# A change to a kernel

A Trainium2 kernel in raw Bass. Each change is traced through the code before it is run; then its result is given, and at the end why.

## The inputs

From the reference program:

~~~python
D_MODEL = 1024
BATCH = 1
SEQ = 256
DEPTH = 2
HEAD_DIM = 64
GDN_HEADS = 6
RET_HEADS = 4
MLSTM_HEADS = 6
GDN_WIDTH = GDN_HEADS * HEAD_DIM
RET_WIDTH = RET_HEADS * HEAD_DIM
MLSTM_WIDTH = MLSTM_HEADS * HEAD_DIM
D_MIX = GDN_WIDTH + RET_WIDTH + MLSTM_WIDTH
CONV_WIDTH = 4
CHUNK = 64
ROPE_BASE = 10000.0
N_GROUPS = 4
EXPERTS_PER_GROUP = 8
N_EXPERTS = N_GROUPS * EXPERTS_PER_GROUP
TOP_K = 2
D_EXPERT = D_MODEL // 4
EPS = 1e-6
IN_SPLITS = (3 * GDN_WIDTH, GDN_WIDTH, GDN_HEADS, GDN_HEADS,
             RET_WIDTH, RET_WIDTH, RET_WIDTH, RET_WIDTH,
             2 * MLSTM_WIDTH, MLSTM_WIDTH, MLSTM_WIDTH, MLSTM_HEADS, MLSTM_HEADS)
D_IN_PROJ = sum(IN_SPLITS)
kernel_name = 'hymba_style_gdn_retention_mlstm_hmoe'
_drawn_inputs = setup_inputs
def setup_inputs(seed: int = 0) -> dict:
    key = jax.random.key(seed)
    ks = jax.random.split(key, 24)
    f32 = jnp.float32
    L = DEPTH
    def normal(k, shape, scale):
        return scale * jax.random.normal(k, shape, f32)
    def gain(k, shape):
        return 1.0 + 0.02 * jax.random.normal(k, shape, f32)
    a_init = jax.random.uniform(ks[4], (L, GDN_HEADS), f32, 1.0, 16.0)
    dt = jnp.exp(jax.random.uniform(ks[5], (L, GDN_HEADS), f32, math.log(1e-3), math.log(1e-1)))
    dt_bias = dt + jnp.log(-jnp.expm1(-dt))
    f_bias = jnp.linspace(3.0, 6.0, MLSTM_HEADS, dtype=f32)[None, :] + normal(ks[10], (L, MLSTM_HEADS), 0.1)
    return {
        'x': normal(ks[0], (BATCH, SEQ, D_MODEL), 1.0),
        'norm_mix': gain(ks[1], (L, D_MODEL)),
        'w_in': normal(ks[2], (L, D_MODEL, D_IN_PROJ), D_MODEL ** -0.5),
        'gdn_conv': normal(ks[3], (L, CONV_WIDTH, 3 * GDN_WIDTH), CONV_WIDTH ** -0.5),
        'gdn_a_log': jnp.log(a_init),
        'gdn_dt_bias': dt_bias,
        'gdn_norm': gain(ks[6], (L, GDN_WIDTH)),
        'ret_norm': gain(ks[7], (L, RET_WIDTH)),
        'mlstm_conv': normal(ks[8], (L, CONV_WIDTH, 2 * MLSTM_WIDTH), CONV_WIDTH ** -0.5),
        'mlstm_i_bias': normal(ks[9], (L, MLSTM_HEADS), 0.1),
        'mlstm_f_bias': f_bias,
        'mlstm_norm': gain(ks[11], (L, MLSTM_WIDTH)),
        'w_out': normal(ks[12], (L, D_MIX, D_MODEL), D_MIX ** -0.5),
        'norm_ffn': gain(ks[13], (L, D_MODEL)),
        'router_group': normal(ks[14], (L, D_MODEL, N_GROUPS), D_MODEL ** -0.5),
        'router_expert': normal(ks[15], (L, D_MODEL, N_EXPERTS), D_MODEL ** -0.5),
        'router_bias': normal(ks[16], (L, N_EXPERTS), 0.01),
        'expert_gate': normal(ks[17], (L, N_EXPERTS, D_MODEL, D_EXPERT), D_MODEL ** -0.5),
        'expert_up': normal(ks[18], (L, N_EXPERTS, D_MODEL, D_EXPERT), D_MODEL ** -0.5),
        'expert_down': normal(ks[19], (L, N_EXPERTS, D_EXPERT, D_MODEL), D_EXPERT ** -0.5),
        'norm_final': gain(ks[20], (D_MODEL,)),
    }
def setup_inputs(seed=0):
    import zlib
    import numpy as np
    out = dict(_drawn_inputs(seed))
    spreads = {}
    factors = {'ret_norm': 4.353,
     'mlstm_i_bias': 64.0,
     'norm_final': 25.769,
     'gdn_norm': 8.326,
     'mlstm_norm': 3.984,
     'router_bias': 3.616,
     'norm_ffn': 2.793}
    for name, (base, spread) in spreads.items():
        noise = np.random.default_rng([zlib.crc32(name.encode()), seed]).standard_normal(out[name].shape)
        drawn = base * np.exp(spread * noise) if base else spread * noise
        out[name] = __import__('jax').numpy.asarray(drawn.astype(out[name].dtype))
    for name, factor in factors.items():
        out[name] = (out[name] * factor).astype(out[name].dtype)
    return out
~~~

## The kernel

This version passes the check below. Parts that the changes do not touch are left out, as marked.

~~~python
from contextlib import ExitStack
import math
import concourse.bass as bass
from concourse import mybir
F32 = mybir.dt.float32
BF16 = mybir.dt.bfloat16
U32 = mybir.dt.uint32
I32 = mybir.dt.int32
ALU = mybir.AluOpType
ACT = mybir.ActivationFunctionType
AX_X = mybir.AxisListType.X
P = 128
LAYERS = 2
D = 1024
T = 256
TT = T // P
KD = D // P
HD = 64
GH, RH, MH = 6, 4, 6
GP, RP, MP = GH // 2, RH // 2, MH // 2
MIX = GP + RP + MP
# ... lines 22 to 31 left out
CAP = P // 4
# ... lines 33 to 36 left out
QK_SCALE = HD ** -0.5
GW, RW, MW = GH * HD, RH * HD, MH * HD
# ... lines 39 to 49 left out
PROJ = [(("gdn", s), [(COLS * s, min(COLS, 3 * GW - COLS * s))]) for s in range(5)]
PROJ.insert(1, ("gatesT", [(C_B, 2 * GH), (C_I, 2 * MH)]))
PROJ += [(("gate", 0), [(C_Z, COLS)]), (("gate", 1), [(C_Z + COLS, P)]), (("gate", 2), [(C_RG, RW)]),
         (("gate", 3), [(C_MO, COLS)]), (("gate", 4), [(C_MO + COLS, P)])]
PROJ += [(("rqk", 0), [(C_RQ, COLS)]), (("rqk", 1), [(C_RQ + RW, COLS)])]
PROJ += [(("mv", s), [(C_MV + P * s, P)]) for s in range(2)]
PROJ += [(("mqk", s), [(C_MQ + COLS * s, COLS)]) for s in range(3)]
PROJ += [(("rv", 0), [(C_RV, RW)]), (("mv", 2), [(C_MV + 2 * P, P)])]
# ... lines 58 to 66 left out
LATE = ["before", "headsum"]
CONST = ["cum", "nsuffix"]
LEVELS = [2 ** i for i in range(1, 6)]
HALF = GH * TT * HD
NLVL = P + len(LEVELS) * HD
TRIO = GH // 2
# ... lines 73 to 81 left out
NLATE = len(LATE) * P + 32
NRW = KD * NLOG
# ... lines 84 to 94 left out
def load_plan():
# ... lines 96 to 100 left out
    for _ in range(LAYERS):
        wide = expert_slots(ring)
        turns = {b: [last.get(b)] for b in ring + wide[0:2]}
# ... lines 104 to 109 left out
            gone(wide[m % len(wide)], "moe", turns)
        loads = []
        for b in [ring[i % RING] for i in range(NMIX)] + [wide[m % len(wide)] for m in range(NMOE)]:
            landed[b] = landed.get(b, 0) + 16
            loads.append((b, turns[b].pop(0), landed[b]))
        plan.append((loads, wide[NMOE % len(wide)], last["D"][1], last["Y"][1], mixed))
        ring = sorted(ring, key=lambda b: last[b][1])
# ... lines 117 to 123 stand in the diff
    front += [(("gate", 3), 7), (("A", 0), 1), (("A", 1), 0), (("A", 2), 3), (("gate", 4), 6)]
    inv = []
    for lev in range(1, 7):
        inv += [("W", lev, g) for g in range(2)] + [("X", lev, g) for g in range(2)]
        inv += [("Z", lev, g, j) for g in range(2) for j in range(TT)]
    inv = [(name, (i + 2) % 6) for i, name in enumerate(inv)]
    inv += [(("rqk", 0), 7), (("rqk", 1), 6), (("mv", 0), 7)]
    late = [(("mqk", 0), 2), ("u1", 3), ("t1", 6), (("mqk", 1), 4), ("u2", 5)] + [(("o", p), (3, 1, 0)[p]) for p in range(GP)]
    late += [(("rs", h), (2, 6, 7, 5)[h]) for h in range(RH)] + [(("mqk", 2), 4)] + [(("on", p), (2, 6, 7)[p]) for p in range(GP)]
    late += [(("rv", 0), 3), (("mv", 2), 4), (("o", 3), 5), (("o", 4), 7), (("ms", 0), 6), (("ms", 1), 2), (("on", 3), 0), (("on", 4), 1)]
    late += [(("ms", 2), 3), (("ms", 3), 4), (("ms", 4), 0), (("ms", 5), 1), (("wo", 2), 2), (("o", 5), 6), (("wo", 3), 3), (("o", 6), 7)]
    late += [(("wo", 0), 0), (("o", 7), 5), (("on", 5), 4), (("wo", 1), 1), (("on", 6), 6), (("on", 7), 7)]
    late += [("logits", 4), ("nsum", 6), ("rank", 5)] + [(("xt", i), i) for i in range(4)]
    return front + inv + late
def trunk(nc, x_in, consts, level_masks, params, w_mix, router_w, e_gate, e_up, e_down, gain_final, row_store, out):
    loads, gain_slot, last_use, scratch_free, y_free, last_mix = load_plan()
    bank_of, uses, per_layer = {}, [0] * 8, {}
    for name, b in psum_plan():
        bank_of[name] = (b, uses[b])
        uses[b] += 1
    with ExitStack() as ctx:
        def sb(name, shape, dt=F32):
            return ctx.enter_context(nc.sbuf_tensor(name, shape, dt))
        def sem(name, each_layer=0):
            made = ctx.enter_context(nc.semaphore(name))
            per_layer[made.num] = each_layer
            return made
# ... lines 151 to 161 left out
        kqp = shared[:, o:o + 6 * T].rearrange("p (c a t) -> p c a t", c=GP, a=2)
        o += 6 * T
        kf = shared[:, o:o + 3 * T].rearrange("p (c t) -> p c t", c=GP)
# ... lines 165 to 194 left out
        late = space[:, NRW:NRW + NLATE]
        pars = space[:, NRW + NLATE:NRW + NLATE + LAYERS * NPAR].rearrange("p (l n) -> p l n", l=LAYERS)
        gffn = sb("gffn", [P, LAYERS, KD])
        ones = sb("ones", [P, P])
        epsc = sb("epsc", [P, 1])
# ... lines 200 to 219 left out
        fold = late[:, len(LATE) * P:NLATE]
# ... lines 221 to 226 left out
        def c(name):
            if name in LATE:
                return late[:, LATE.index(name) * P:(LATE.index(name) + 1) * P]
            return kept[:, KEPT.index(name), :] if name in KEPT else cst[:, CONST.index(name), :]
# ... lines 231 to 237 left out
        AE = [shared[:, HALF * i:HALF * (i + 1)] for i in range(3)] + [raw[:, HALF * i:HALF * (i + 1)] for i in range(3)]
        AE = [a.rearrange("p (m t) -> p m t", m=12) for a in AE]
# ... lines 240 to 243 left out
        sqn = xxt[:, 0:6 * T].rearrange("p (c t) -> p c t", c=6)
        rn = xxt[:, 6 * T:12 * T].rearrange("p (c t) -> p c t", c=6)
# ... lines 246 to 254 left out
        rkf = work[:, NKQ:NKQ + 512].rearrange("p (c t) -> p c t", c=RP)
# ... lines 256 to 259 left out
        gsq = late_buf[:, 1280:2048].rearrange("p (c t) -> p c t", c=GP)
        rtmp = kqp[:, 0:RP, 1, :]
        rsq = kq[:, 4096:4608].rearrange("p (c t) -> p c t", c=2)
        rrr = kq[:, 2560:3072].rearrange("p (c t) -> p c t", c=2)
# ... lines 264 to 283 left out
        ps = ctx.enter_context(nc.psum_tensor("ps", [P, 8, 512], F32))
        full = [sem(f"bank_full{b}", uses[b]) for b in range(8)]
        free = [sem(f"bank_free{b}", uses[b]) for b in range(8)]
# ... lines 287 to 299 left out
        gdn_decays_in = [sem(f"gdn_decays_in{p}", 16) for p in range(GP)]
# ... lines 301 to 306 left out
        sq_ready = sem("sq_ready", 3)
# ... lines 308 to 312 left out
        kq_ready = sem("kq_ready", GH)
        vb_ready = sem("vb_ready", 3)
        a_ready = sem("a_ready", 3)
        xt0_ready = sem("xt0_ready", 3)
        xt_ready = sem("xt_ready", 12)
        xe_ready = sem("xe_ready", 12)
        x_ready = sem("x_ready", 12)
        w_ready = sem("w_ready", 12)
# ... lines 321 to 326 stand in the diff
        partner_in = [sem(f"partner_in{a}", 64) for a in range(2)]
        rows_stored = sem("rows_stored", 32)
        decays_in = sem("decays_in", 16 * MH)
        floors_in = sem("floors_in", 16 * MH)
        rq_ready = sem("rq_ready", 2)
        val_ready = sem("val_ready", 3)
        mq_ready = sem("mq_ready", 6)
        gate_ready = sem("gate_ready", 7)
        rdec_ready = sem("rdec_ready", RH)
        p_ready = sem("p_ready", RH + MH)
# ... lines 337 to 350 left out
        sums = sem("sums")
# ... lines 352 to 397 left out
        def upto(l, s, n):
            return l * per_layer[s.num] + n
# ... lines 400 to 405 left out
        def _(sync):
            first = loads[0][0][0]
            for j in range(4):
                sync.dma_start(xT[:, 2 * j:2 * j + 2, :], x_in[:, 2 * j:2 * j + 2, :]).then_inc(x_loaded[j], 16)
                part = slice(j * SLOT // 4, (j + 1) * SLOT // 4)
# ... lines 411 to 418 left out
            for l in range(LAYERS):
# ... lines 420 to 422 left out
                for i in range(1 - l, NMIX):
# ... lines 424 to 436 left out
                    if i == 16:
                        by_pair_row = row_store[l, 2].rearrange("(p r) t -> p r t", r=32)
                        sync.wait_ge(gdn_rows_stored, upto(l, gdn_rows_stored, 16))
                        for p in range(GP):
                            sync.dma_start(KQ[:, 2 * p:2 * p + 2, 1, 0:T],
                                           row_store[l, 2, 32 * p:32 * p + 2, :].unsqueeze(0).to_broadcast([P, 2, T])).then_inc(gdn_decays_in[p], 16)
                        for a in range(2):
                            sync.dma_start(betab[64 * a:64 * a + 64, :, :],
                                           by_pair_row[:, 2 + a, :].unsqueeze(0).to_broadcast([64, GP, T])).then_inc(betas_in, 16)
                    if l == 0 and i == 2:
                        sync.dma_start(late, consts[:, NCONST:NCONST + NLATE]).then_inc(late_in, 16)
                        sync.dma_start(shapes[:, 0:NCONST], consts[:, 0:NCONST]).then_inc(const_in, 16)
                    if l and i == 5:
                        sync.wait_ge(moe_freed, scratch_free[l - 1])
                        sync.dma_start(late, consts[:, NCONST:NCONST + NLATE]).then_inc(late_in, 16)
# ... lines 452 to 454 left out
                for m in range(NMOE):
# ... lines 456 to 463 left out
                    if m == 7:
                        sync.wait_ge(mix_ready, upto(l, mix_ready, GP))
# ... lines 466 to 472 left out
                    src = (e_gate, e_up, e_down)[m % 12 // 4]
                    sync.dma_start(slot[b], src[l, 4 * (m // 12) + m % 4]).then_inc(arrived[b], 16)
# ... lines 475 to 481 left out
        def _(pool):
            pool.memset(ones[:, :], 1.0).then_inc(init_done, 1)
            pool.memset(epsc[:, :], EPS).then_inc(init_done, 1)
# ... lines 485 to 506 left out
        def _(pe):
# ... lines 508 to 511 left out
            def begin(name):
                b, n = bank_of[name]
                if n or l:
                    pe.wait_ge(free[b], upto(l, free[b], n))
                return ps[:, b, :]
            def done(ins, name):
                ins.then_inc(full[bank_of[name][0]], 1)
# ... lines 519 to 525 left out
            def release():
                if held:
                    name = held.pop()
                    b, n = bank_of[name]
                    pe.wait_ge(full[b], upto(l, full[b], n + 1))
                    pe.sem_inc(mix_freed, 2 if name == ("mv", 0) else 1)
            def tile_cm(name, ct, ks=range(KD), ready=None):
                i = SLOT_OF[name]
                if ct == 0 and ks[0] == 0:
                    begin(name)
                    have_slot(i)
                bank = ps[:, bank_of[name][0], ct * T:(ct + 1) * T]
                for k in ks:
                    if ready:
                        ready(k)
                    mm = pe.matmul(bank, slot_w(i)[:, k, ct * P:(ct + 1) * P], hT3[:, k, :], start=(k == 0), stop=(k == KD - 1))
                if ct == WIDTH[name] // P - 1 and ks[-1] == KD - 1:
                    done(mm, name)
                    release()
                    held.append(name)
            def project_cm(name):
                for ct in range(WIDTH[name] // P):
                    tile_cm(name, ct)
            for l in range(LAYERS):
# ... lines 550 to 553 left out
                bank = begin(("gdn", 0))
                if l == 0:
                    for _ in range(WARM):
                        pe.matmul(ps[:, 3, 0:P], ones[:, :], ones[:, :], start=True, stop=True)
                else:
                    have_slot(0)
                def first_tile(ct, ks):
                    for k in ks:
                        if ct == 0 and k % 2 == 0:
                            pe.wait_ge(hU_ready, upto(l, hU_ready, k // 2 + 1))
                        mm = pe.matmul(bank[:, ct * T:(ct + 1) * T], slot_w(0)[:, k, ct * P:(ct + 1) * P], hU[:, k, :],
                                       start=(k == 0 and ct == 0), stop=(k == KD - 1 and ct == 1), skip_group_check=True)
# ... lines 566 to 577 left out
                sq_bank = begin("ssq")
                pe.wait_ge(sq_summed, upto(l, sq_summed, 1))
                done(pe.matmul(sq_bank[:, 0:T], ones[:, :], sq_in[:, 0, :], start=True, stop=True), "ssq")
                done(first_tile(1, range(4 if l else 6, KD)), ("gdn", 0))
                held.append(("gdn", 0))
                tile_cm(("gdn", 1), 0, ready=lambda k: pe.wait_ge(hT_ready, upto(l, hT_ready, k + 1)))
                gbank = begin("gatesT")
                have_slot(1)
                for k in range(KD):
                    part = slice(32 * (k % 4), 32 * (k % 4) + 32)
                    mm = pe.matmul(gbank[part, 0:T], slot_w(1)[:, k, 0:32], hT3[:, k, :], start=(k < 4), stop=(k >= 4),
                                   skip_group_check=True)
                done(mm, "gatesT")
                release()
                held.append("gatesT")
                tile_cm(("gdn", 1), 1)
                gbank = begin("gates")
# ... lines 595 to 600 left out
                done(mm, "gates")
                project_cm(("gdn", 2))
# ... lines 603 to 605 left out
                bank = begin("rows")
                for j in range(TT):
                    o_ = bank[0:96, j * P:(j + 1) * P]
                    pe.matmul(o_, selin[:, 0, j, :], c("cum"), start=True, stop=(j == 0))
                    if j:
                        pe.matmul(o_, selin[:, 2, 0, :], ones[:, :], start=False, stop=True)
                for j in range(TT):
                    mm = pe.matmul(bank[0:96, T + j * P:T + (j + 1) * P], selin[:, 1, j, :], c("ident"), start=True, stop=True)
                done(mm, "rows")
                bank = begin("cols")
                pe.matmul(bank[:, 0:24], c("cum"), dpos[:, :, :].rearrange("p j c -> p (j c)"), start=True, stop=False,
                          skip_group_check=True)
                pe.matmul(bank[:, 18:24], ones[:, :], dpos[:, 0, GH:GH + MH], start=False, stop=True, skip_group_check=True)
                mm = pe.matmul(bank[:, 24:24 + GH], c("nsuffix"), dpos[:, 0, 0:GH], start=True, stop=True)
                done(mm, "cols")
# ... lines 621 to 633 stand in the diff
                    bank = begin(("vt", p))
                    for j in range(TT):
                        mm = pe.transpose(bank[:, j * P:(j + 1) * P], raw3[:, 6 + p, j * P:(j + 1) * P], c("ident"))
                    done(mm, ("vt", p))
                def scores(p):
                    pe.wait_ge(kq_in_ready, upto(l, kq_in_ready, p + 1))
                    for a in range(2):
                        bank = begin(("kq0", 2 * p + a))
                        done(pe.matmul(bank[:, :], kf[half(a), p, 0:P], kqp[half(a), p, :, :], start=True, stop=True),
                             ("kq0", 2 * p + a))
                    for a in range(2):
                        bank = begin(("kq1", 2 * p + a))
                        done(pe.matmul(bank[:, 0:T], kf[half(a), p, P:T], kqp[half(a), p, :, P:T], start=True, stop=True),
                             ("kq1", 2 * p + a))
                def turn_scores(g):
                    bank = begin(("A", g))
# ... lines 650 to 653 left out
                    done(mm, ("A", g))
                tile_cm(("gate", 2), 0)
                scores(0)
                tile_cm(("gate", 2), 1)
                scores(1)
                tile_cm(("gate", 3), 0)
                scores(2)
                turn_scores(0)
                tile_cm(("gate", 3), 1)
                turn_scores(1)
                turn_scores(2)
                project_cm(("gate", 4))
                def beside(name, parts):
                    i = SLOT_OF[name]
                    n = WIDTH[name]
                    bank = ps[:, bank_of[name][0], :]
                    if parts[0] == 0:
                        begin(name)
# ... lines 672 to 678 left out
                    if parts[-1] == 7:
                        done(mm, name)
                        release()
                        held.append(name)
                def transpose_even(lev, g):
                    bank = begin(("X", lev, g))
# ... lines 685 to 687 left out
                    done(mm, ("X", lev, g))
                def filler(lev, behind):
                    if lev < 5:
                        tile_cm(("rqk", lev // 3), (lev - 1) % 2, range(4 * behind, 4 * behind + 4))
                    else:
                        j = lev - 5
                        bank = begin(("mv", 0)) if j == 0 and behind == 0 else ps[:, bank_of[("mv", 0)][0], :]
                        i = SLOT_OF[("mv", behind)]
# ... lines 696 to 700 left out
                        if behind:
                            release()
                            if j:
                                done(mm, ("mv", 0))
                                held.append(("mv", 0))
                for lev in range(1, 7):
                    for g in range(2):
                        bank = begin(("W", lev, g))
# ... lines 709 to 713 left out
                        for i, h in enumerate(range(TRIO * g, TRIO * g + TRIO)):
                            for j in range(TT):
                                mm = pe.matmul(bank[half(j), i * HD:(i + 1) * HD], AE[lev - 1][:, 2 * h + j, :],
                                               columns(XT[:, 2 * h + j, :], lev, 1), start=True, stop=True)
                        done(mm, ("W", lev, g))
# ... lines 719 to 721 left out
                    rows_ = HD if lev == 6 else P
                    for g in range(2):
                        z = [begin(("Z", lev, g, j)) for j in range(TT)]
                        pe.wait_ge(w_ready, upto(l, w_ready, 2 * (lev - 1) + g + 1))
                        pe.wait_ge(x_ready, upto(l, x_ready, 2 * (lev - 1) + g + 1))
                        for i, h in enumerate(range(TRIO * g, TRIO * g + TRIO)):
                            for j in range(TT):
                                mm = pe.matmul(z[j][0:rows_, i * HD:(i + 1) * HD], XC[half(j), h, 0:rows_], WC[half(j), h, :],
                                               start=True, stop=True)
                                if i == TRIO - 1:
                                    done(mm, ("Z", lev, g, j))
                    filler(lev, 1)
                tile_cm(("mqk", 0), 0)
                bank = begin("u1")
                pe.wait_ge(xt_ready, upto(l, xt_ready, 12))
                pe.wait_ge(vb_ready, upto(l, vb_ready, 3))
                for h in range(GH):
                    mm = pe.matmul(bank[:, h * HD:(h + 1) * HD], XT[:, 2 * h, :], vb[:, 0, h * HD:(h + 1) * HD],
                                   start=True, stop=True)
                done(mm, "u1")
                tile_cm(("mqk", 0), 1)
                bank = begin("t1")
                pe.wait_ge(u_ready, upto(l, u_ready, 1))
                for h in range(GH):
                    mm = pe.matmul(bank[:, h * HD:(h + 1) * HD], KQ[:, h, 0, P:2 * P], vb[:, 0, h * HD:(h + 1) * HD],
                                   start=True, stop=True)
                done(mm, "t1")
                tile_cm(("mqk", 1), 0)
                bank = begin("u2")
                pe.wait_ge(t1_ready, upto(l, t1_ready, 1))
                for h in range(GH):
                    mm = pe.matmul(bank[:, h * HD:(h + 1) * HD], XT[:, 2 * h + 1, :], vb[:, 1, h * HD:(h + 1) * HD],
                                   start=True, stop=True)
                done(mm, "u2")
                def pair_out(bank, c0, value, weights):
                    for a in range(2):
                        pe.matmul(bank[half(a), c0:c0 + T], value(a, 0), weights[a][:, 0:T], start=True, stop=False)
                    for a in range(2):
                        mm = pe.matmul(bank[half(a), c0 + P:c0 + T], value(a, 1), weights[a][:, T:384], start=False, stop=True)
                    return mm
                def head(of, p):
                    return lambda a, j: of[:, j, (2 * p + a) * HD:(2 * p + a + 1) * HD]
                def head_norm(cidx, src):
# ... lines 765 to 770 stand in the diff
                    pe.matmul(bank[:, 0:T], rkf[r_, h // 2, 0:P], kqp[r_, h // 2, 0, :], start=True, stop=True)
                    done(pe.matmul(bank[:, T:384], rkf[r_, h // 2, P:T], kqp[r_, h // 2, 0, P:T], start=True, stop=True), ("rs", h))
                def m_scores(p):
                    for a in range(2):
                        bank = begin(("ms", 2 * p + a))
                        pe.matmul(bank[:, 0:T], kf[half(a), p, 0:P], kqp[half(a), p, 1, :], start=True, stop=True)
                        done(pe.matmul(bank[:, T:384], kf[half(a), p, P:T], kqp[half(a), p, 1, P:T], start=True, stop=True),
                             ("ms", 2 * p + a))
                def m_out(p):
                    bank = begin(("o", 5 + p))
                    pe.wait_ge(p_ready, upto(l, p_ready, RH + 2 * p + 2))
                    pair_out(bank, 0, head(vm, p), [mprob[:, 2 * p, :], mprob[:, 2 * p + 1, :]])
                    done(pair_out(bank, T, lambda a, j: ones[:, 0:64],
                                  [mprob[:, 2 * p, :], mprob[:, 2 * p + 1, :]]), ("o", 5 + p))
                tile_cm(("mqk", 1), 1)
                pe.wait_ge(u_ready, upto(l, u_ready, 2))
                for p in range(GP):
                    bank = begin(("o", p))
                    done(pair_out(bank, 0, head(vb, p), [KQ[:, 2 * p, 1, :], KQ[:, 2 * p + 1, 1, :]]), ("o", p))
                pe.wait_ge(rq_ready, upto(l, rq_ready, 2))
# ... lines 791 to 798 stand in the diff
                pe.wait_ge(val_ready, upto(l, val_ready, 2))
                for p in range(RP):
                    bank = begin(("o", 3 + p))
                    pe.wait_ge(p_ready, upto(l, p_ready, 2 * p + 2))
                    done(pair_out(bank, 0, head(vr, p), rprob[2 * p:2 * p + 2]), ("o", 3 + p))
                pe.wait_ge(mq_ready, upto(l, mq_ready, 4))
                m_scores(0)
                release()
# ... lines 807 to 814 stand in the diff
                def project_out(n, ks):
                    b = bank_of[("wo", n)][0]
                    for k in ks:
                        have_slot(NPROJ + k // 2)
                        w = slot[loads[l][NPROJ + k // 2][0]][:, k % 2 * D + n * COLS:k % 2 * D + (n + 1) * COLS]
                        for i in range(2):
                            mm = pe.matmul(ps[:, b, i * T:(i + 1) * T], w[:, i * P:(i + 1) * P], mixT[:, k, :],
                                           start=(k == 0 and i == 0), stop=(k == KD - 1 and i == 1), skip_group_check=True)
# ... lines 823 to 825 left out
                def weights_read(turn, n):
                    pe.wait_ge(wo_read, upto(l, wo_read, turn))
                    pe.sem_inc(mix_freed, n)
                def buffers_read(name, n):
                    b, u = bank_of[name]
                    pe.wait_ge(full[b], upto(l, full[b], u + 1))
                    pe.sem_inc(mix_freed, n)
                def begin_out(n):
                    begin(("wo", n))
                    return project_out(n, range(GP))
                pe.wait_ge(mix_ready, upto(l, mix_ready, GP))
                begin_out(2)
                buffers_read(("ms", 5), 3)
# ... lines 839 to 844 left out
                head_norm(5, msq[:, 0, :])
                begin_out(1).then_inc(wo_read, 1)
                pe.wait_ge(mix_ready, upto(l, mix_ready, GP + RP))
                buffers_read(("o", 7), 3)
                head_norm(6, msq[:, 1, :])
# ... lines 850 to 853 left out
                head_norm(7, msq[:, 2, :])
# ... lines 855 to 862 left out
                def logits(n):
                    b = bank_of["logits"][0]
                    pe.wait_ge(x_mixed, upto(l, x_mixed, n + 1))
                    for k in (2 * n, 2 * n + 1):
                        for j in range(TT):
                            mm = pe.matmul(ps[:, b, j * T:j * T + COPIES * NLOG], xT[:, k, j * P:(j + 1) * P],
                                           rws[:, k:k + 1, :].to_broadcast([P, COPIES, NLOG]),
                                           start=(k == 0 and j == 0), stop=(k == KD - 1 and j == TT - 1), skip_group_check=True)
                    return mm
                for n in range(D // COLS):
                    done(project_out(n, [6, 7]), ("wo", n))
                    if n == 0:
                        weights_read(3, 1)
                    if n == 2:
                        begin("logits")
# ... lines 878 to 882 left out
                done(logits(3), "logits")
                bank = begin("nsum")
                pe.wait_ge(x_summed, upto(l, x_summed, 1))
                for j in range(TT):
                    mm = pe.matmul(bank[:, j * P:(j + 1) * P], hT3[:, 0, j * P:(j + 1) * P], ones[:, :], start=True, stop=True)
                done(mm, "nsum")
                for j in range(TT):
                    for half_ in range(2):
                        bank = begin(("xt", 2 * j + half_))
                        for kk in range(4):
                            mm = pe.matmul(bank[:, kk * P:(kk + 1) * P], xT[:, half_ * 4 + kk, j * P:(j + 1) * P], c("ident"),
                                           start=(kk == 0), stop=(kk == 3), skip_group_check=True)
                        done(mm, ("xt", 2 * j + half_))
                bank = begin("rank")
                pe.wait_ge(mask_ready, upto(l, mask_ready, 1))
                pe.matmul(bank[:, 0:64], c("before"), pick[:, 0, :, :], start=True, stop=False, skip_group_check=True)
                pe.matmul(bank[:, 32:96], ones[:, :], pick[:, 0, 0:1, :].to_broadcast([P, 2, EXPERTS]), start=False, stop=False,
                          skip_group_check=True)
                mm = pe.matmul(bank[:, 64:96], ones[:, :], pick[:, 0, 1, :], start=False, stop=True, skip_group_check=True)
                done(mm, "rank")
                b, u = bank_of["rank"]
                pe.wait_ge(full[b], upto(l, full[b], u + 1))
                pe.sem_inc(mix_freed, 1)
                for b in (4, 6, 7):
                    pe.wait_ge(free[b], upto(l, free[b], uses[b]))
# ... lines 908 to 919 left out
                b = bank_of["rank"][0]
                pe.wait_ge(free[b], upto(l, free[b], uses[b]))
                pe.wait_ge(routed, upto(l, routed, 1))
                for q in range(QUADS):
# ... lines 924 to 929 left out
                    with pe.Fori(0, nv) as r:
                        n = rounds_done(pe, rounds)
                        for m in range(2):
                            for i in range(4):
# ... lines 934 to 936 left out
                                for k in (2 * i, 2 * i + 1):
                                    for e in range(4):
                                        c0 = (k % 2 * 4 + e) * DE
                                        mm = pe.matmul(ps[32 * e:32 * e + 32, 5 + m, 0:DE], hq[:, k, 32 * e:32 * e + 32],
                                                       w[:, c0:c0 + DE], start=(k == 0), stop=(k == KD - 1), skip_group_check=True)
# ... lines 942 to 954 left out
                        def down(h, f):
                            w = slot_of(8 + 2 * h + f)
                            for e in range(4):
                                mm = pe.matmul(ps[32 * e:32 * e + 32, 5 + h, :], hmT[:, f, 32 * e:32 * e + 32],
                                               w[:, e * 512:(e + 1) * 512], start=(f == 0), stop=(f == 1), skip_group_check=True)
                            mm.then_inc(slot_done, 1)
                        def scatter(h, part):
                            if l + 1 < LAYERS:
                                for k in (4 * h + 2 * part, 4 * h + 2 * part + 1):
                                    mm = pe.matmul(ps[:, k // 2, k % 2 * T:(k % 2 + 1) * T], ysb[:, h, k % 4 * P:(k % 4 + 1) * P],
                                                   PwT[:, 0:T], start=False, stop=False, skip_group_check=True)
                            else:
                                j = 1 - part
                                mm = pe.matmul(ps[:, 2 * j + h, :], PwT[:, j * P:(j + 1) * P], ysb[:, h, :],
                                               start=False, stop=False, skip_group_check=True)
# ... lines 970 to 982 left out
        def _(act):
# ... lines 984 to 987 left out
            def link(ins):
                chain[0] += 1
                ins.then_inc(act_chain, 1)
                act.wait_ge(act_chain, chain[0])
            def get(name):
                b, n = bank_of[name]
                act.wait_ge(full[b], upto(l, full[b], n + 1))
                return ps[:, b, :]
            def conv_in(name, tiles, cin, i0):
                bank = get(name)
                for n_, _ in enumerate(tiles):
# ... lines 999 to 1001 left out
                    ins = act.activation(cin[:, i % 3, 3:3 + T], bank[:, n_ * T:(n_ + 1) * T], ACT.Copy)
                    link(ins)
                    act.sem_inc(cin_ready, 1)
                act.sem_inc(free[bank_of[name][0]], 1)
            def gates(s):
                bank = get(("gate", s))
# ... lines 1008 to 1011 left out
                act.sem_inc(free[bank_of[("gate", s)][0]], 1)
# ... lines 1013 to 1015 left out
            for l in range(LAYERS):
# ... lines 1017 to 1028 left out
                bank = get("ssq")
                link(act.activation(rstd_row[:, :], bank[:, 0:T], ACT.Ln, scale=1.0 / D, bias=epsc[:, :]))
                act.sem_inc(free[bank_of["ssq"][0]], 1)
                act.activation(rstd_row[:, :], rstd_row[:, :], ACT.Exp, scale=-0.5).then_inc(rstd_ready, 1)
                act.wait_ge(par_in, 16 * (l + 1))
                act.activation(ea[:, :], pv(l, "a_log", 0, GH), ACT.Exp).then_inc(gates_e, 1)
                act.wait_ge(gates_z, upto(l, gates_z, 1))
                link(act.activation(sp[:, 2, :, :], sp[:, 1, :, :], ACT.Exp, scale=-1.0))
                act.activation(sp[:, 3, :, :], sp[:, 2, :, :], ACT.Ln, bias=1.0).then_inc(gates_e, 1)
                act.wait_ge(gates_col, upto(l, gates_col, 1))
                act.activation(beta[:, :, :], sp[:, 0, :, 0:GH], ACT.Exp).then_inc(gates_e, 1)
# ... lines 1040 to 1042 left out
                conv_in(("gdn", 1), (2, 3), cin_g, 2)
                for t in (0, 1):
                    convolved(t)
                conv_in(("gdn", 2), (4, 5), cin_g, 4)
                for t in (2, 3, 4, 5):
                    convolved(t)
                act.wait_ge(raw_ready, upto(l, raw_ready, 6))
                for s in range(3):
                    act.activation(sqn[:, 2 * s:2 * s + 2, :], raw3[:, 2 * s:2 * s + 2, :], ACT.Square).then_inc(sq_ready, 1)
                conv_in(("gdn", 3), (6, 7), cin_g, 6)
                conv_in(("gdn", 4), (8,), cin_g, 8)
                for t in (6, 7, 8):
                    convolved(t)
                if l == 0:
# ... lines 1057 to 1066 stand in the diff
                for p in range(GP):
                    act.activation(betab[:, p, :], betab[:, p, :], ACT.Exp).then_inc(beta_ready, 1)
                gates(1)
                for h in range(GH):
                    act.wait_ge(earg_ready, upto(l, earg_ready, h + 1))
                    act.activation(KQ[:, h, 1, :], KQ[:, h, 1, :], ACT.Exp).then_inc(e_ready, 1)
                gates(2)
                get(("kq1", GH - 1))
                for g in range(3):
                    bank = get(("A", g))
                    own = bank.rearrange("p (m t) -> p m t", m=4)
                    for lev in range(1, 7):
                        ins = act.activation(AE[lev - 1][:, 4 * g:4 * g + 4, :].rearrange("p m t -> p (m t)"), columns(own, lev, 0), ACT.Copy)
                    link(ins)
                    act.sem_inc(a_ready, 1)
                    act.sem_inc(free[bank_of[("A", g)][0]], 1)
                gates(3)
                def rotary_in(a):
                    bank = get(("rqk", a))
                    link(act.activation(rraw[a], bank.rearrange("p (c t) -> p c t", c=2), ACT.Copy))
                    act.sem_inc(rraw_ready, 1)
                    act.sem_inc(free[bank_of[("rqk", a)][0]], 1)
                def values(name, dst):
                    bank = get(name)
                    n = T if name == ("mv", 0) else WIDTH[name]
                    link(act.activation(dst, bank[:, 0:TT * n].rearrange("p (j c) -> p j c", j=TT), ACT.Copy))
                    act.sem_inc(val_ready, 1)
                    act.sem_inc(free[bank_of[name][0]], 1)
                for lev in range(1, 7):
# ... lines 1096 to 1102 left out
                    for g in range(2):
                        bank = get(("X", lev, g))
                        link(act.activation(XC[:, TRIO * g:TRIO * g + TRIO, :], bank[:, 0:TRIO * P], ACT.Copy))
                        act.sem_inc(x_ready, 1)
                        act.sem_inc(free[bank_of[("X", lev, g)][0]], 1)
                    if lev == 1:
                        gates(4)
                        act.activation(mixT[:, 5:8, :], mixT[:, 5:8, :], ACT.Tanh, scale=0.5).then_inc(gate_ready, 1)
# ... lines 1111 to 1116 left out
                    if lev == 6:
                        values(("mv", 0), vm[:, :, 0:2 * P])
                def mlstm_in(s):
                    conv_in(("mqk", s), (0, 1), cin_m, 9 + 2 * s)
                def solved(i, name):
                    bank = get(name)
                    link(act.activation(vb[:, i, :], bank[:, 0:GW], ACT.Copy))
                    act.sem_inc(u_ready, 1)
                    act.sem_inc(free[bank_of[name][0]], 1)
# ... lines 1126 to 1130 left out
                def out_rr(cidx, dst):
                    bank = get(("on", cidx))
                    link(act.activation(dst, bank[:, 0:T], ACT.Ln, scale=1.0 / HD, bias=epsc[:, :]))
                    act.sem_inc(free[bank_of[("on", cidx)][0]], 1)
                    act.activation(dst, dst, ACT.Exp, scale=-0.5).then_inc(o_rr_ready, 1)
                for p in range(GP):
                    bank = get(("o", p))
                    act.activation(gsq[:, p, :], bank[:, 0:T], ACT.Square).then_inc(o_sq_ready, 1)
# ... lines 1139 to 1146 stand in the diff
                    dst = kqp[:, t, 1, :] if t < MP else kf[:, t - MP, :]
                    act.activation(dst, src, ACT.Silu).then_inc(mq_ready, 1)
                def m_weights(p):
                    for h in (2 * p, 2 * p + 1):
                        act.wait_ge(earg_ready, upto(l, earg_ready, GH + h + 1))
                        act.activation(mprob[:, h, :], mprob[:, h, :], ACT.Exp).then_inc(e_ready, 1)
                def m_floor(p):
                    act.activation(mem[p], mem[p], ACT.Exp, scale=-1.0).then_inc(floor_ready, 1)
                def m_abs(p):
                    bank = get(("o", 5 + p))
                    act.activation(mden[:, p, :], bank[:, T:2 * T], ACT.Abs).then_inc(em_ready, 1)
                def m_square(p):
                    act.wait_ge(o_sq_in, upto(l, o_sq_in, p + 1))
                    act.activation(msq[:, p, :], mh[:, p, :], ACT.Square).then_inc(o_sq_ready, 1)
# ... lines 1161 to 1166 left out
                act.wait_ge(floors_in, upto(l, floors_in, 16 * MH))
                for p in range(MP):
                    m_floor(p)
                values(("rv", 0), vr[:, :, :])
                for p in range(MP):
                    m_weights(p)
                values(("mv", 2), vm[:, :, 2 * P:3 * P])
# ... lines 1174 to 1181 stand in the diff
                m_square(1)
                m_abs(2)
                out_rr(5, mrr[:, 0, :])
                m_square(2)
                out_rr(6, mrr[:, 1, :])
                out_rr(7, mrr[:, 2, :])
                for n in range(4):
                    act.wait_ge(x_mixed, upto(l, x_mixed, n + 1))
                    act.activation(hT3[:, 2 * n:2 * n + 2, :], xT[:, 2 * n:2 * n + 2, :], ACT.Square).then_inc(x_squared, 1)
                bank = get("nsum")
                link(act.activation(ss[:, 2:4], bank[:, 0:TT * P:P], ACT.Ln, scale=1.0 / D, bias=epsc[:, :]))
                act.sem_inc(free[bank_of["nsum"][0]], 1)
                act.activation(ss[:, 4:6], ss[:, 2:4], ACT.Exp, scale=-0.5).then_inc(rstd_ready, 1)
                act.wait_ge(rstd_ready, upto(l, rstd_ready, 2))
                for j in range(TT):
                    get(("xt", 2 * j + 1))
                    b = bank_of[("xt", 2 * j)][0]
                    act.activation(xn3[:, j, :], ps[:, b:b + 2, :].rearrange("p b n -> p (b n)"), ACT.Copy,
                                   scale=ss[:, 4 + j:5 + j]).then_inc(xn_ready, 1)
                    act.wait_ge(xn_ready, upto(l, xn_ready, j + 1))
                    act.sem_inc(free[b], 1)
                    act.sem_inc(free[b + 1], 1)
# ... lines 1204 to 1206 left out
                act.activation(rt[:, 0, 24:28], rt[:, 0, 20:24], ACT.Exp, scale=ss[:, 4:5])
                act.activation(rt[:, 1, 24:28], rt[:, 1, 20:24], ACT.Exp, scale=ss[:, 5:6]).then_inc(route_exp, 1)
                act.wait_ge(route_in, upto(l, route_in, 2))
                act.activation(rt[:, :, 60:61], rt[:, :, 59:60], ACT.Exp).then_inc(route_exp, 1)
# ... lines 1211 to 1236 left out
            for i, j in enumerate((1, 0)):
# ... lines 1238 to 1241 left out
                act.activation(ss[:, j:j + 1], ss[:, 6 + j:7 + j], ACT.Ln, scale=1.0 / D, bias=ss[:, 2 + j:3 + j]).then_inc(final_sq, 1)
                act.wait_ge(final_sq, 2 * i + 4)
                act.activation(ss[:, 4 + j:5 + j], ss[:, j:j + 1], ACT.Exp, scale=-0.5).then_inc(final_rstd, 1)
            act.wait_ge(final_rstd, 2)
            act.wait_ge(gained_half, 2)
            act.activation(fin[:, 0, 0:512], fin[:, 0, 0:512], ACT.Copy, scale=ss[:, 4:5]).then_inc(out_first, 1)
# ... lines 1248 to 1250 left out
        def _(dve):
# ... lines 1252 to 1256 left out
            def link(ins):
                chain[0] += 1
                ins.then_inc(dve_chain, 1)
                dve.wait_ge(dve_chain, chain[0])
            def get(name):
                b, n = bank_of[name]
                dve.wait_ge(full[b], upto(l, full[b], n + 1))
                return ps[:, b, :]
            def free_(name):
                dve.sem_inc(free[bank_of[name][0]], 1)
# ... lines 1267 to 1282 left out
            for l in range(LAYERS):
# ... lines 1284 to 1286 left out
                if l == 0:
                    for j in range(4):
                        ks = slice(2 * j, 2 * j + 2)
# ... lines 1290 to 1327 left out
                bias = pv(l, "bias3", 0, 24).unsqueeze(1).to_broadcast([P, TT, 24])
# ... lines 1329 to 1446 left out
                for lev in range(1, 7):
                    for g in range(2):
                        bank = get(("W", lev, g))
                        w = WC[:, TRIO * g:TRIO * g + TRIO, :]
                        src = bank[:, 0:TRIO * HD].rearrange("p (h t) -> p h t", h=TRIO)
# ... lines 1452 to 1481 left out
                def head_result(cidx, src, rr):
                    dve.wait_ge(o_rr_ready, upto(l, o_rr_ready, cidx + 1))
# ... lines 1484 to 1591 left out
                def select(q4, ids, n):
                    for j in range(TT):
                        rkq = sel[:, 0, j, q4].unsqueeze(2).to_broadcast([P, 4, CAP])
                        ins = TTn(Psel[:, j, :].rearrange("p (e s) -> p e s", e=4), ids.unsqueeze(1).to_broadcast([P, 4, CAP]),
                                  rkq, ALU.is_equal)
                    ins.then_inc(psel_ready, 1)
                def weigh(q4, n):
                    dve.wait_ge(psel_ready, n * 2 + 1)
                    for j in range(TT):
                        wq = sel[:, 1, j, q4].unsqueeze(2).to_broadcast([P, 4, CAP])
                        ins = TTn(Pwt[:, j, :].rearrange("p (e s) -> p e s", e=4),
                                  Psel[:, j, :].rearrange("p (e s) -> p e s", e=4), wq, ALU.mult)
                    ins.then_inc(psel_ready, 1)
                def selected(n, halves=range(2)):
                    for half in halves:
                        dve.wait_ge(gath_full, n * 2 + half + 1)
                        TTn(hq[:, half * 4:half * 4 + 4, :], ps[:, 4 + 3 * half, :].rearrange("p (k s) -> p k s", k=4),
                            gq[:, half * 4:half * 4 + 4].unsqueeze(2).to_broadcast([P, 4, P]), ALU.mult).then_inc(hq_ready, 1)
# ... lines 1610 to 1674 left out
    row, col = i[:, None], i[None, :]
    tiles = {
        "ident": row == col, "cum": row <= col, "nsuffix": -1.0 * (row > col),
        "before": row < col, "headsum": row // HD == col // HD,
    }
# ... lines 1680 to 1685 left out
    tiles = {n: a.astype(np.float32) for n, a in tiles.items()}
# ... lines 1687 to 1699 left out
    for half in range(2):
# ... lines 1701 to 1737 left out
~~~

## The check

Each version is built for the chip and then run in the instruction-level simulator with its race detector on. The run must end, and the outputs must be finite and agree with the reference within bounds. A version can fail by a data race, a semaphore race, a deadlock, NaN or inf, wrong values, a read of memory that it has not written, or a refusal by the build. The simulator fills memory that was never written with NaN and refuses most reads of bytes that still belong to an earlier tile. The race detector takes semaphore waits and drains, with what follows from them, as order. Queue order serves between TensorE's matmuls and transposes, except in the row-tile case below; on another engine it does not order a compute instruction's write after an earlier compute instruction's read, whatever the distance. It also counts as data races, when nothing orders them, two engines on one PSUM bank and 32-partition quadrant, reads included; two matmuls from different row tiles of one tiling mode into one bank and quadrant; and two Pool instructions in which different Q7 cores both read or both write the same 16 partitions, the cores being counted from each operand's start partition. A wait on an engine's compute instruction covers its earlier compute instructions. Most reads of SBUF or PSUM bytes last written under another tensor's name are refused, padding included.

## Change 1, to the kernel above

~~~diff
--- before.py
+++ after.py
@@ -117,7 +117,7 @@
     return [p[0] for p in plan], plan[-1][1], last, [p[2] for p in plan], [p[3] for p in plan], [p[4] for p in plan]
 def psum_plan():
     front = [(("gdn", 0), 4), ("ssq", 5), (("gdn", 1), 7), ("gatesT", 6), ("gates", 0), (("gdn", 2), 1), ("rows", 2), ("cols", 3)]
-    front += [(("gdn", 3), 4), (("gdn", 4), 5), (("gate", 0), 6)] + [(("nrm", s), (7, 0, 1)[s]) for s in range(3)]
+    front += [(("gdn", 3), 4), (("gdn", 4), 5), (("gate", 0), 6)] + [(("nrm", s), (7, 2, 0, 3, 1, 4)[s]) for s in range(6)]
     front += [(("gate", 1), 1)] + [(("vt", p), (6, 2, 3)[p]) for p in range(GP)] + [(("gate", 2), 4)]
     for p, b in enumerate(((6, 2, 3, 1), (5, 6, 3, 0), (2, 4, 5, 6))):
         front += [(("kq0", 2 * p), b[0]), (("kq0", 2 * p + 1), b[1]), (("kq1", 2 * p), b[2]), (("kq1", 2 * p + 1), b[3])]
@@ -321,6 +321,7 @@
         u_ready = sem("u_ready", 2)
         t1_ready = sem("t1_ready", 1)
         o_sq_ready = sem("o_sq_ready", MIX)
+        head_logs = sem("head_logs", 15)
         o_sq_in = sem("o_sq_in", MP)
         o_rr_ready = sem("o_rr_ready", MIX)
         rraw_ready = sem("rraw_ready", 2)
@@ -621,13 +622,19 @@
                 project_cm(("gdn", 3))
                 project_cm(("gdn", 4))
                 tile_cm(("gate", 0), 0)
-                for s in range(3):
-                    bank = begin(("nrm", s))
-                    pe.wait_ge(sq_ready, upto(l, sq_ready, s + 1))
-                    done(pe.matmul(bank[:, :], c("headsum"), sqn[:, 2 * s:2 * s + 2, :], start=True, stop=True), ("nrm", s))
-                tile_cm(("gate", 0), 1)
                 def half(a):
                     return slice(64 * a, 64 * a + 64)
+                def head_sums(names, src):
+                    for t in range(2):
+                        bank = begin(names[t])
+                        for a in range(2):
+                            mm = pe.matmul(bank[half(a if t == 0 else 1 - a), 0:T], ones[half(a), 0:HD], src[half(a), t, :],
+                                           start=True, stop=True)
+                        done(mm, names[t])
+                for s in range(3):
+                    pe.wait_ge(sq_ready, upto(l, sq_ready, s + 1))
+                    head_sums([("nrm", 2 * s), ("nrm", 2 * s + 1)], sqn[:, 2 * s:2 * s + 2, :])
+                tile_cm(("gate", 0), 1)
                 project_cm(("gate", 1))
                 pe.wait_ge(raw_ready, upto(l, raw_ready, 9))
                 for p in range(GP):
@@ -765,6 +772,9 @@
                     bank = begin(("on", cidx))
                     pe.wait_ge(o_sq_ready, upto(l, o_sq_ready, cidx + 1))
                     done(pe.matmul(bank[:, 0:T], c("headsum"), src, start=True, stop=True), ("on", cidx))
+                def two_head_norms(cidx, src):
+                    pe.wait_ge(o_sq_ready, upto(l, o_sq_ready, cidx + 2))
+                    head_sums([("on", cidx), ("on", cidx + 1)], src)
                 def r_scores(h):
                     bank = begin(("rs", h))
                     r_ = half(h % 2)
@@ -791,8 +801,8 @@
                 for h in range(RH):
                     r_scores(h)
                 tile_cm(("mqk", 2), 0)
-                for p in range(GP):
-                    head_norm(p, gsq[:, p, :])
+                two_head_norms(0, gsq[:, 0:2, :])
+                head_norm(2, gsq[:, 2, :])
                 tile_cm(("mqk", 2), 1)
                 beside(("rv", 0), range(8))
                 beside(("mv", 2), range(8))
@@ -807,8 +817,7 @@
                 pe.wait_ge(floors_in, upto(l, floors_in, 16 * MH))
                 pe.wait_ge(earg_ready, upto(l, earg_ready, GH + MH))
                 pe.sem_inc(mix_freed, 2)
-                for p in range(RP):
-                    head_norm(3 + p, rsq[:, p, :])
+                two_head_norms(3, rsq[:, 0:2, :])
                 for p in (1, 2):
                     pe.wait_ge(mq_ready, upto(l, mq_ready, 4 + p))
                     m_scores(p)
@@ -1057,10 +1066,15 @@
                     act.wait_ge(const_in, 16)
                 act.preload_act_table_set(LN_EXP)
                 for s in range(3):
-                    bank = get(("nrm", s))
-                    ins = act.activation(rn[:, 2 * s:2 * s + 2, :], bank[:, :], ACT.Ln, bias=epsc[:, :])
-                    link(ins)
-                    act.sem_inc(free[bank_of[("nrm", s)][0]], 1)
+                    bank = get(("nrm", 2 * s))
+                    act.activation(rn[:, 2 * s, :], bank[:, 0:T], ACT.Ln, bias=epsc[:, :]).then_inc(head_logs, 1)
+                    bank = get(("nrm", 2 * s + 1))
+                    for a in range(2):
+                        act.activation(rn[64 * a:64 * a + 64, 2 * s + 1, :], bank[64 - 64 * a:128 - 64 * a, 0:T], ACT.Ln,
+                                       bias=epsc[64 - 64 * a:128 - 64 * a, :]).then_inc(head_logs, 1)
+                    act.wait_ge(head_logs, upto(l, head_logs, 3 * s + 3))
+                    act.sem_inc(free[bank_of[("nrm", 2 * s)][0]], 1)
+                    act.sem_inc(free[bank_of[("nrm", 2 * s + 1)][0]], 1)
                     act.activation(rn[:, 2 * s:2 * s + 2, :], rn[:, 2 * s:2 * s + 2, :], ACT.Exp, scale=-0.5).then_inc(rn_ready, 1)
                 gates(0)
                 act.wait_ge(betas_in, upto(l, betas_in, 32))
@@ -1139,8 +1153,19 @@
                 for h in range(RH):
                     lgam = math.log(1.0 - 2.0 ** (-5.0 - h))
                     act.activation(rprob[h], dist[:, :], ACT.Exp, scale=lgam).then_inc(rdec_ready, 1)
-                for p in range(GP):
-                    out_rr(p, gsq[:, p, :])
+                def two_out_rr(cidx, dst, turn):
+                    bank = get(("on", cidx))
+                    act.activation(dst[:, 0, :], bank[:, 0:T], ACT.Ln, scale=1.0 / HD, bias=epsc[:, :]).then_inc(head_logs, 1)
+                    bank = get(("on", cidx + 1))
+                    for a in range(2):
+                        act.activation(dst[64 * a:64 * a + 64, 1, :], bank[64 - 64 * a:128 - 64 * a, 0:T], ACT.Ln, scale=1.0 / HD,
+                                       bias=epsc[64 - 64 * a:128 - 64 * a, :]).then_inc(head_logs, 1)
+                    act.wait_ge(head_logs, upto(l, head_logs, 9 + 3 * turn))
+                    act.sem_inc(free[bank_of[("on", cidx)][0]], 1)
+                    act.sem_inc(free[bank_of[("on", cidx + 1)][0]], 1)
+                    act.activation(dst, dst, ACT.Exp, scale=-0.5).then_inc(o_rr_ready, 2)
+                two_out_rr(0, gsq[:, 0:2, :], 1)
+                out_rr(2, gsq[:, 2, :])
                 def mlstm_silu(t):
                     act.wait_ge(conv_ready, upto(l, conv_ready, 9 + t + 1))
                     src = acc_m[:, t % 4, :]
@@ -1174,8 +1199,7 @@
                 for p in range(RP):
                     bank = get(("o", 3 + p))
                     act.activation(rsq[:, p, :], bank[:, 0:T], ACT.Square).then_inc(o_sq_ready, 1)
-                for p in range(RP):
-                    out_rr(3 + p, rrr[:, p, :])
+                two_out_rr(3, rrr[:, 0:2, :], 2)
                 m_abs(0)
                 m_square(0)
                 m_abs(1)
~~~

### Trace

1. The hunks in order.
 - `psum_plan`: three `nrm` uses (banks 7, 0, 1) become six (7, 2, 0, 3, 1, 4). `uses[2]`, `uses[3]` and `uses[4]` grow by one.
 - New semaphore `head_logs`, 15 per layer.
 - PE: `head_sums` makes K=64, M=64 matmuls from `ones`; the three `nrm` matmuls become twelve.
 - PE: `two_head_norms`, used for `on` 0/1 (banks 2, 6) and `on` 3/4 (banks 0, 1).
 - ACT: per s, three Ln into `rn`, then one wait and one Exp.
 - ACT: `two_out_rr` for pairs 0/1 and 3/4, with `o_rr_ready` raised by 2.

2. Are the sums the same? For t=0, a=0 the matmul takes rows 0-63 and writes partitions 0-63; a=1 maps 64-127 to 64-127. For t=1, `half(... 1 - a)` sends rows 0-63 to partitions 64-127 and rows 64-127 to 0-63. ACT reads for a=0 `bank[64:128]` into `rn[0:64, 2s+1]`, and for a=1 `bank[0:64]` into `rn[64:128]`. The swap is undone. `headsum` is `row // HD == col // HD`, a sum over 64 rows copied to 64 columns, exactly what a 64x64 block of ones gives. Scale 1.0 stays for `nrm`, 1/HD for `on`. Values agree.

3. Are the operands legal? lhsT `ones[half(a), 0:HD]` and rhs `src[half(a), t, :]` both start at 64a. Output is 256 fp32 columns in one bank, starting at partition 0 or 64. The Trainium skill (TensorE) takes the row tile from the SBUF start and the column tile from the PSUM start, at 0/32/64/96; all four positions fit. In ACT, input and bias share start 64-64a and only the SBUF output starts elsewhere. `ones` and `epsc` are fully memset, and both are already read by the `ssq` matmul and Ln. `half` now stands above `head_sums`. No legality fault.

4. Do row tiles collide? In one bank the two matmuls come from rows 0 and 64, but their outputs are partitions 0-63 and 64-127, so quadrants 0-1 against 2-3. t=0 and t=1 use different banks: 7/2, 0/3, 1/4, then 2/6 and 0/1. The same row tile goes to the other half only in the other bank. `start=True` clears only the quadrants written (the Trainium skill's PSUM page), so the a=1 matmul leaves a=0's data and bits alone. The check's conflict needs one bank and one quadrant; none arises.

5. Does one increment on the a=1 matmul cover a=0, which is another row tile? The TensorE page states that matmuls complete in program order, making a single increment on the last tile sound; the check likewise lets a wait cover earlier instructions. Closed.

6. Bank turns in layer 0, counting from the plan:
 - Bank 7: `gdn 1` n=0, `nrm 0` n=1.
 - Bank 2: `rows` 0, `nrm 1` 1, `vt 1` 2.
 - Bank 0: `gates` 0, `nrm 2` 1.
 - Bank 3: `cols` 0, `nrm 3` 1, `vt 2` 2.
 - Bank 1: `gdn 2` 0, `nrm 4` 1, `gate 1` 2.
 - Bank 4: `gdn 0` 0, `gdn 3` 1, `nrm 5` 2, `gate 2` 3.
 PE begins `nrm 0..5`, then `gate 1`, `vt`, `gate 2`: the same order per bank. The `WARM` matmuls into bank 3 precede `cols`, and `nrm 3` waits for the free of `cols`. Layer 1 adds the enlarged `uses`, which also sizes the semaphores, so `upto` agrees.

7. Can the six begins deadlock? Bank 4 needs `gdn 3` freed: `conv_in(("gdn", 3), ...)` precedes the `nrm` loop on ACT. Bank 1 needs `gdn 2`, freed earlier still. Banks 2 and 3 need `rows` and `cols` freed. ACT's printed part never gets them, and the DVE lines 1329 to 1446 are left out. A cycle would need those frees to stand behind a wait for something that PE or ACT gives only after these begins, such as `rn_ready`. The old plan needed them only by `vt 1` and `vt 2`, so this wait is truly earlier. The printed lines show no such dependency; this stays a residual risk.

8. `head_logs`: s=0 gives 3, waited 3; s=1 gives 6; s=2 gives 9, against `3 * s + 3`. Turn 1 gives 12, waited `9 + 3 * 1`; turn 2 gives 15, waited 15. Layer 1 starts at 15, and `upto` adds 15. Only ACT increments and waits, so no other increment can meet a wait. Both bank frees and the Exp follow the wait, so all Ln reads and writes are finished by then.

9. In-place `gsq`: could the Ln overwrite squares that PE still reads? The Ln into `dst[:, 0, :]` follows `get(("on", 0))`, hence both matmuls reading `gsq[:, 0, :]`. The Ln into index 1 follows `get(("on", 1))`. `head_norm(2)` reads `gsq[:, 2, :]`, untouched until its own `get`. `rrr` is at columns 2560-3071 of `kq` and `rsq` at 4096-4607, disjoint.

10. Waits on the squares: `two_head_norms(0)` waits for 2 and `two_head_norms(3)` for 5. ACT posts squares 1-3 in one loop before `two_out_rr(0)`, and squares 4 and 5 in one loop before `two_out_rr(3)`. PE issued `o 0..2`, respectively `o 3` and `o 4`, before each wait. No cycle.

11. `o_rr_ready`: 2, 3, 5, 6, 7, 8 per layer, equal to MIX=8. DVE waits `cidx + 1`; for cidx 0 value 2 satisfies 1, and for cidx 3 value 5 satisfies 4, with both results written. Is `then_inc(..., 2)` on an engine instruction allowed? The Trainium skill's overview says compute semaphores go by 1, and no other printed compute `then_inc` uses 2, though `sem_inc(mix_freed, 2)` does. A refusal is not shown, so some risk remains.

12. ACT reading one bank while PE fills its partner touches different banks, and each read follows its own `get`. `headsum` is still loaded and still used by `head_norm(2)`; the removed matmuls' waits for the squares, `sq_ready` and `o_sq_ready`, are kept.

13. Forecast: no certain fault was found. The riskiest new access is ACT's crossed read of `nrm 2s+1`, closed by `get(("nrm", 2 * s + 1))` and the swapped slices. The remaining doubts are the unseen place where `rows` and `cols` are freed, which could be a deadlock, and the increment of 2. A pass is expected.

Verdict before the run: it passes the check (chance of passing: 77 in 100).

### Result

The version passed the check. It also gave the right result on a Trainium2 chip.

## Why change 1 passed

A near version failed with a data race:

~~~text
PsumBankConflict: PSUM bank conflict (core 0): PE WRITE(ps) and the earlier PE WRITE(ps) both use PSUM bank 7, partitions 64-95, and nothing orders them: the earlier instruction is PE instruction #117 and engine PE is only synchronized with PE instructions through #99. PSUM collision: two Tensor Engine matmuls from different row tiles (stationary operands at SBUF partitions 64 and 0, tiling mode 64x64) write the same PSUM bank quadrant (partitions 64-127 and 64-127) without ordering. The PE array runs different row tiles of one tiling mode concurrently; on trn2 this is NRT error 1004 (PSUM_COLLISION) at 4 or more fp32 columns per matmul and silently wrong sums at 1-2 columns.
[cut]
~~~

From that version to this one (the hunks that bear on the fault; 2 others are left out):

~~~diff
--- before.py
+++ after.py
@@ -118,5 +118,5 @@
 def psum_plan():
     front = [(("gdn", 0), 4), ("ssq", 5), (("gdn", 1), 7), ("gatesT", 6), ("gates", 0), (("gdn", 2), 1), ("rows", 2), ("cols", 3)]
-    front += [(("gdn", 3), 4), (("gdn", 4), 5), (("gate", 0), 6)] + [(("nrm", s), (7, 0, 1)[s]) for s in range(3)]
+    front += [(("gdn", 3), 4), (("gdn", 4), 5), (("gate", 0), 6)] + [(("nrm", s), (7, 2, 0, 3, 1, 4)[s]) for s in range(6)]
     front += [(("gate", 1), 1)] + [(("vt", p), (6, 2, 3)[p]) for p in range(GP)] + [(("gate", 2), 4)]
     for p, b in enumerate(((6, 2, 3, 1), (5, 6, 3, 0), (2, 4, 5, 6))):
@@ -130,6 +130,6 @@
     inv += [(("rqk", 0), 7), (("rqk", 1), 6), (("mv", 0), 7)]
     late = [(("mqk", 0), 2), ("u1", 3), ("t1", 6), (("mqk", 1), 4), ("u2", 5)] + [(("o", p), (3, 1, 0)[p]) for p in range(GP)]
-    late += [(("rs", h), (2, 6, 7, 5)[h]) for h in range(RH)] + [(("mqk", 2), 4)] + [(("on", 0), 2), (("on", 2), 7)]
-    late += [(("rv", 0), 3), (("mv", 2), 4), (("o", 3), 5), (("o", 4), 7), (("ms", 0), 6), (("ms", 1), 2), (("on", 3), 0)]
+    late += [(("rs", h), (2, 6, 7, 5)[h]) for h in range(RH)] + [(("mqk", 2), 4)] + [(("on", p), (2, 6, 7)[p]) for p in range(GP)]
+    late += [(("rv", 0), 3), (("mv", 2), 4), (("o", 3), 5), (("o", 4), 7), (("ms", 0), 6), (("ms", 1), 2), (("on", 3), 0), (("on", 4), 1)]
     late += [(("ms", 2), 3), (("ms", 3), 4), (("ms", 4), 0), (("ms", 5), 1), (("wo", 2), 2), (("o", 5), 6), (("wo", 3), 3), (("o", 6), 7)]
     late += [(("wo", 0), 0), (("o", 7), 5), (("on", 5), 4), (("wo", 1), 1), (("on", 6), 6), (("on", 7), 7)]
@@ -625,15 +625,14 @@
                 def half(a):
                     return slice(64 * a, 64 * a + 64)
-                def head_sums(bank, src):
+                def head_sums(names, src):
                     for t in range(2):
+                        bank = begin(names[t])
                         for a in range(2):
-                            to = half(a if t == 0 else 1 - a)
-                            mm = pe.matmul(bank[to, t * T:(t + 1) * T], ones[half(a), 0:HD], src[half(a), t, :], start=True, stop=True,
-                                           skip_group_check=True)
-                    return mm
+                            mm = pe.matmul(bank[half(a if t == 0 else 1 - a), 0:T], ones[half(a), 0:HD], src[half(a), t, :],
+                                           start=True, stop=True)
+                        done(mm, names[t])
                 for s in range(3):
-                    bank = begin(("nrm", s))
                     pe.wait_ge(sq_ready, upto(l, sq_ready, s + 1))
-                    done(head_sums(bank, sqn[:, 2 * s:2 * s + 2, :]), ("nrm", s))
+                    head_sums([("nrm", 2 * s), ("nrm", 2 * s + 1)], sqn[:, 2 * s:2 * s + 2, :])
                 tile_cm(("gate", 0), 1)
                 project_cm(("gate", 1))
@@ -775,7 +774,6 @@
                     done(pe.matmul(bank[:, 0:T], c("headsum"), src, start=True, stop=True), ("on", cidx))
                 def two_head_norms(cidx, src):
-                    bank = begin(("on", cidx))
                     pe.wait_ge(o_sq_ready, upto(l, o_sq_ready, cidx + 2))
-                    done(head_sums(bank, src), ("on", cidx))
+                    head_sums([("on", cidx), ("on", cidx + 1)], src)
                 def r_scores(h):
                     bank = begin(("rs", h))
~~~

The change swaps output halves for t=1, so both row tiles write both partition halves. `bank[half(a if t == 0 else 1 - a), 0:T]` sends stationary rows 64-127 to partitions 64-127 at t=0, a=1, and rows 0-63 to partitions 64-127 at t=1, a=0. `bank = begin(names[t])` inside the t loop keeps these apart, with `(7, 2, 0, 3, 1, 4)[s]` giving each t its own bank. Within one bank, the two row tiles then touch different quadrants.

The near version took one bank per pair, `bank = begin(("nrm", s))`, and wrote t=1 at `t * T:(t + 1) * T` of it. Its columns were disjoint, but the bank was not. The message names bank 7, the bank of `("nrm", 0)`, and stationary operands at SBUF partitions 64 and 0 both writing partitions 64-127. That is the (t=0, a=1) matmul followed by the (t=1, a=0) one.

The rule is in the message and on the PSUM skill page: different row tiles of one tiling mode may not write one bank and quadrant unordered, whatever the columns. The `on` pairs had the same layout through `two_head_norms`. The run stopped at bank 7, so their conflict is not run. They are split by the same `begin(names[t])`, over banks 2/6 and 0/1.

The trace in hindsight. The forecast was right. Step 4 decided it: "The same row tile goes to the other half only in the other bank" is exactly what separates this version from the near one. The bank turns of step 6, the `head_logs` counts 3, 6, 9, 12, 15 and the `o_rr_ready` counts 2, 3, 5, 6, 7, 8 all recount correctly. Step 7 rested on left-out lines for the frees of `rows` and `cols`; the passing run settles that no deadlock arises from them. Step 11 left open whether `then_inc(o_rr_ready, 2)` is accepted; the passing check and the correct chip run settle it for this instruction.

To carry over. When a TensorE product is split into 64-row tiles whose outputs cross to the other partition half, list stationary start, bank and output quadrants for every matmul. Where different row tiles of one tiling mode would meet in one bank and quadrant with nothing ordering them, disjoint columns do not help; separate banks do.
